# A change to a kernel

A Trainium2 kernel in raw Bass. Each change is traced through the code before it is run; then its result is given, and at the end why.

## The inputs

From the reference program:

~~~python
D_MODEL = 1024
BATCH = 1
SEQ = 1024
DEPTH = 1
CHUNK = 64
NORM_EPS = 1e-6
HG_HEADS = 4
HG_DK = 128
HG_DV = 128
HG_KEY = HG_HEADS * HG_DK
HG_VAL = HG_HEADS * HG_DV
GLA_HEADS = 4
GLA_DK = 64
GLA_DV = 128
GLA_KEY = GLA_HEADS * GLA_DK
GLA_VAL = GLA_HEADS * GLA_DV
GLA_RANK = 16
GLA_TAU = 16.0
ML_HEADS = 4
ML_DK = 64
ML_DV = 128
ML_KEY = ML_HEADS * ML_DK
ML_VAL = ML_HEADS * ML_DV
CONV_K = 4
D_MIX = HG_VAL + GLA_VAL + ML_VAL
SEGMENTS = (
    ("hg_q", HG_KEY), ("hg_f", HG_KEY), ("hg_i", HG_VAL), ("hg_z", HG_VAL),
    ("gla_q", GLA_KEY), ("gla_k", GLA_KEY), ("gla_v", GLA_VAL), ("gla_a", GLA_RANK), ("gla_z", GLA_VAL),
    ("ml_q", ML_KEY), ("ml_k", ML_KEY), ("ml_v", ML_VAL), ("ml_i", ML_HEADS), ("ml_f", ML_HEADS),
    ("ml_o", ML_VAL), ("ml_z", ML_VAL),
)
N_IN = (3 * HG_KEY + HG_VAL) - HG_KEY + HG_VAL + (2 * GLA_KEY + 2 * GLA_VAL + GLA_RANK) + (2 * ML_KEY + 3 * ML_VAL + 2 * ML_HEADS)
_first_inputs = first_inputs
RET_HEADS = 4
def setup_inputs(seed=0):
    out = dict(first_inputs(seed))
    for name, value in second_inputs(seed + 1).items():
        if name != "x":
            out[name + "_2"] = value
    for name, value in third_inputs(seed + 2).items():
        if name != "x":
            out[name + "_3"] = value
    return out
def setup_inputs(seed=0):
    import zlib
    import numpy as np
    out = dict(_drawn_inputs(seed))
    spreads = {}
    factors = {}
    for name, (base, spread) in spreads.items():
        noise = np.random.default_rng([zlib.crc32(name.encode()), seed]).standard_normal(out[name].shape)
        drawn = base * np.exp(spread * noise) if base else spread * noise
        out[name] = jnp.asarray(drawn.astype(out[name].dtype))
    for name, factor in factors.items():
        out[name] = (out[name] * factor).astype(out[name].dtype)
    return out
~~~

## The kernel

This version passes the check below. Parts that the changes do not touch are left out, as marked.

~~~python
from contextlib import ExitStack
import numpy as np
import concourse.bass as bass
from concourse import mybir
from concourse.alu_op_type import AluOpType as ALU
ACT = mybir.ActivationFunctionType
F32 = mybir.dt.float32
F32R = mybir.dt.float32r
U32 = mybir.dt.uint32
P = 128
T = 1024
D = 1024
KD = D // P
C = 128
NCH = T // C
# ... lines 16 to 74 left out
class TokenScales:
    def __init__(self, core, st, g1, g2, x, parked, park):
        self.core, self.g1, self.g2, self.x, self.parked, self.park = core, g1, g2, x, parked, park
        self.acc, self.sq = st.sb("acc", [P, 2, T]), st.sb("sq", [P, 2, T])
# ... lines 79 to 81 left out
        self.gains_step, self.squared, self.summed, self.totalled, self.var_step, self.var_ready, self.rooted = (
            st.sem(n) for n in ("gains_step", "squared", "summed", "totalled", "var_step", "var_ready", "rooted"))
# ... lines 84 to 87 left out
        core = self.core
# ... lines 89 to 94 left out
    def square(self, act, e, added):
# ... lines 96 to 99 left out
        act.activation(dst, self.x[:, e, :], ACT.Square).then_inc(self.squared, 1)
    def sum(self, dve, e):
        g, sq, acc = self.core.gains[:, 0, e:e + 1], self.sq[:, e % 2, :], self.acc
        dve.wait_ge(self.squared, e + 1)
# ... lines 104 to 106 left out
        else:
            dve.wait_ge(self.summed, e)
            dve.tensor_tensor(acc[:, 0, :], acc[:, 0, :], sq, ALU.add)
            dve.scalar_tensor_tensor(acc[:, 1, :], sq, g, acc[:, 1, :], ALU.mult, ALU.add).then_inc(self.summed, 1)
    def add_up(self, pe):
# ... lines 112 to 117 left out
        pe.wait_ge(self.squared, KD)
# ... lines 119 to 135 left out
def norm_and_first_tile(core, name, x, halves, stream, out, parked, loads=()):
    ring = 4
    with Stage(core.nc, name) as st:
# ... lines 139 to 142 left out
        cut = (even_cut, odd_cut)
        def cut_h(eng, k):
            eng.wait_ge(rounded, k + 1)
            eng.tensor_tensor(halves[1][:, k, :], h[:, k % ring, :], halves[0][:, k, :], ALU.subtract).then_inc(cut[k % 2], 1)
# ... lines 147 to 175 left out
        def _(dve):
            spread_tokens(dve, diag[:, :, :], core.ident[:, :], core.scales[:, 1, :]).then_inc(spread_ready, 1)
            dve.wait_ge(spread_done, 1)
            for k in range(KD):
                if k >= ring:
                    dve.wait_ge(cut[k % 2], (k - ring) // 2 + 1)
# ... lines 182 to 187 left out
        self.core, self.x, self.gain, self.diag, self.scale = core, x, gain, st.sb("diag", [P, NCH, C]), pair(core, 2)
# ... lines 189 to 193 left out
        for half in range(2):
# ... lines 195 to 235 left out
def rms_norm(core, name, src, gain, dst, eps=NORM_EPS, park=None, halves=None, stream=None, loads=()):
    with Stage(core.nc, name) as st:
        sq, acc = st.sb("sq", [P, 2, T]), st.sb("acc", [P, T])
        std, diag = st.sb("std", [P, NCH]), st.sb("diag", [P, NCH, C])
        (squared, added, summed, rooted, inverted, spread_ready, spread_done, normed, parked, rounded, cut, side_loaded) = (
            st.sem(n) for n in ("squared", "added", "summed", "rooted", "inverted", "spread_ready",
# ... lines 242 to 245 left out
        def _(sp):
# ... lines 247 to 251 left out
            if park is not None:
                for k in range(KD):
                    sp.dma_start(park[k * P:(k + 1) * P, :], src[:, k, :]).then_inc(parked, 16)
# ... lines 255 to 262 left out
        def _(act):
            act.activation(acc[:, :], src[:, 0, :], ACT.Square).then_inc(squared, 1)
            for k in range(1, KD):
                if k >= 3:
                    act.wait_ge(added, k - 2)
                act.activation(sq[:, k % 2, :], src[:, k, :], ACT.Square).then_inc(squared, 1)
            act.wait_ge(summed, 1)
            act.activation(std[:, :], total, ACT.Sqrt, bias=core.const(eps)).then_inc(rooted, 1)
            if halves:
                for k in range(KD):
                    act.wait_ge(normed, k + 1)
                    act.activation(halves[0][:, k, :], sq[:, k % 2, :], ACT.Copy).then_inc(rounded, 1)
# ... lines 275 to 286 left out
        def _(dve):
            for k in range(1, KD):
                dve.wait_ge(squared, k + 1)
                if k >= 2:
                    dve.wait_ge(added, k - 1)
                dve.tensor_tensor(acc[:, :], acc[:, :], sq[:, k % 2, :], ALU.add).then_inc(added, 1)
# ... lines 293 to 297 left out
            for k in range(KD + 1):
                if k < KD:
                    if halves and k >= 2:
                        dve.wait_ge(cut, k - 1)
                    dve.scalar_tensor_tensor(sq[:, k % 2, :] if halves else dst[:, k, :], src[:, k, :], core.col(gain, k),
                                             rstd, ALU.mult, ALU.mult).then_inc(normed, 1)
                if halves and k:
                    dve.wait_ge(rounded, k)
                    dve.tensor_tensor(halves[1][:, k - 1, :], sq[:, (k - 1) % 2, :], halves[0][:, k - 1, :],
                                      ALU.subtract).then_inc(cut, 1)
class Stream:
    RING = 2
    def __init__(self, st, wt, y_hi, y_lo):
# ... lines 311 to 314 left out
        self.rounded, self.cut, self.done, self.passed = (st.sem(n) for n in ("w_rounded", "w_cut", "w_done", "w_passed"))
    def load(self, sp, k, u=0, per=0):
        fixed = isinstance(u, int)
        if not fixed or k >= self.RING:
            sp.wait_ge(self.cut, u * per + (k + 1 - self.RING))
        at = (u * per + k) * P if fixed else sp.snap(u * (per * P) + k * P)
        src = self.wt[at:at + P, :] if fixed else self.wt[bass.ds(at, P), :]
        sp.dma_start(self.w[:, k % self.RING, :], src).then_inc(self.loaded[k % self.RING], 16)
    def cut_tile(self, pool, k, u=0, per=0):
        s = k % self.RING
        w, hi, lo = self.w[:, s, :], self.w_hi[:, s, :], self.w_lo[:, s, :]
        if not isinstance(u, int) or k >= self.RING:
            pool.wait_ge(self.done, u * (4 * per) + 4 * (k + 1 - self.RING))
# ... lines 328 to 330 left out
        pool.tensor_tensor(lo, w, hi, ALU.subtract).then_inc(self.cut, 1)
# ... lines 332 to 341 left out
        for half in range(2):
# ... lines 343 to 349 left out
    def multiply_part(self, pe, out, k, part, halves, y_cut=None):
        nk = KD // 2
        for n, (half, ky, t, w, y, start, stop) in enumerate(self.passes(k % self.RING, halves, nk, part)):
            if n == 0:
                pe.wait_ge(self.cut, k + 1)
# ... lines 355 to 357 left out
        ins.then_inc(self.done, 2)
    def multiply_two(self, pe, out, k, u, per, begin, end, halves, kept):
        todo = [(part, p) for part in range(2) for p in self.passes(k % self.RING, halves, KD // 2, part)]
        for n, (part, (half, _, t, w, y, start, stop)) in enumerate(todo):
            if not begin <= n < end:
                continue
            if n == 0:
                pe.wait_ge(self.cut, u * per + (k + 1))
# ... lines 366 to 368 left out
            if stop:
                ins.then_inc(self.done, 1)
    def multiply(self, pe, out, k, u=0, per=0, begin=0, end=48, free=None, y_cut=None, halves=None):
        for n, (half, ky, t, w, y, start, stop) in enumerate(self.passes(k % self.RING, halves or (self.y_hi, self.y_lo))):
            if not begin <= n < end:
                continue
            if n == 0:
                pe.wait_ge(self.cut, u * per + (k + 1))
# ... lines 377 to 384 left out
            if stop:
                ins.then_inc(self.done, 2)
        return ins
class Fill:
    def __init__(self, core, st, stream, pair_n, base, before, kinds, places, ring=2):
        self.core, self.stream, self.out, self.slots = core, stream, pair(core, pair_n), 2 * ring
# ... lines 391 to 401 left out
    def begin(self, act):
        for s in self.stored:
            act.sem_inc(s, 16)
    def keep(self, act, u, n):
        i, half, s = n // 2, n % 2, n % self.slots
# ... lines 407 to 409 left out
        wait_alone(act, self.stream.done, u * (4 * self.per) + (4 * (self.first + i) + 2 * half + 2), self.passed)
# ... lines 411 to 418 left out
    def end(self, act, units):
        for s in range(self.slots):
            act.wait_ge(self.stored[s], units * (32 * self.n // self.slots) + 16)
def joined_projection(core, name, stream, base, halves, gates, first, others, dst, back, gain):
    with Stage(core.nc, name) as st:
# ... lines 424 to 460 left out
        def _(dve):
            residual.spread(dve)
            for e in range(KD):
# ... lines 464 to 467 left out
                dve.wait_ge(stream.done, 4 * (base + e + 1))
# ... lines 469 to 510 left out
class LowerBound:
# ... lines 512 to 516 left out
    def begin(self, dve):
        dve.tensor_tensor(self.e[:, :], self.logits, self.logits, ALU.subtract).then_inc(self.shifted, 1)
# ... lines 519 to 528 left out
class Gates:
    H = 4
    def __init__(self, core, st, stream, w_a2, gl, rows_dram, room, scratch):
        self.core, self.stream, self.w_a2, self.gl, self.rows_dram = core, stream, w_a2, gl, rows_dram
# ... lines 533 to 555 left out
    def activate(self, act):
        core, step = self.core, Chain(act, self.act_step)
        act.wait_ge(self.stream.done, 4)
# ... lines 559 to 576 left out
    def combine(self, dve, freed):
        core, gl, H = self.core, self.gl, self.H
        step = Chain(dve, self.dve_step)
        dve.wait_ge(self.stream.done, 4)
# ... lines 581 to 607 left out
        for n in range(2):
            dve.wait_ge(self.gsoftened, n + 1)
            step(dve.tensor_tensor(gl[:, n, :], gl[:, n, :], self.gmag[:, n, :], ALU.subtract))
            step(dve.tensor_scalar(gl[:, n, :], gl[:, n, :], 1.0 / 16.0, None, ALU.mult))
def hg_branch(core, stream, d, gl, level_mask, fill_kinds, fill_places, parts, y, room):
# ... lines 613 to 618 left out
    with Stage(core.nc, "hg") as st:
# ... lines 620 to 625 left out
        ktok, sq, vT = qs[:, 0, :], qs[:, 1, :], att
        S = {n: st.sem(n) for n in (
            "mask_loaded", "evacuated", "unit_free", "qk_ready", "gate_ready", "log_ready", "expo_ready", "expd",
            "factors", "level_done", "att_kept", "v_turned", "v_kept", "keys_turned", "keys_kept", "update_done",
            "state_ready", "out_done", "squared", "mean_done", "rooted", "dve_step", "passed")}
        A, B = [pair(core, 0), pair(core, 1)], pair(core, 2)
# ... lines 632 to 635 left out
        def done(u, t):
# ... lines 637 to 648 left out
        def _(pe):
            gates.multiply(pe)
            with pe.Fori(0, units) as u:
# ... lines 652 to 658 left out
                pe.wait_ge(S["unit_free"], u + 1)
# ... lines 660 to 698 left out
                pe.wait_ge(S["squared"], u + 1)
                for half in range(2):
                    t = slice(half * 512, half * 512 + 512)
                    ins = pe.matmul(B[:, t], core.mean_p[:, :], sq[:, t], start=True, stop=True)
                ins.then_inc(S["mean_done"], 1)
                fill.advance(pe, u, *span["mean"])
        @block.scalar
        def _(act):
            fill.begin(act)
# ... lines 708 to 710 left out
            with act.Fori(0, units) as u:
                act.wait_ge(stream.done, done(u, 0))
                act.activation(b[:, :], A[1], ACT.Sigmoid, bias=core.col_at("hg_f", u)).then_inc(S["evacuated"], 1)
                act.wait_ge(stream.done, done(u, 1))
# ... lines 715 to 717 left out
                for e in range(LEVELS):
                    act.wait_ge(S["expo_ready"], u * NE + (e + 1))
                    act.activation(ex[:, e % 2, :], ex[:, e % 2, :], ACT.Exp).then_inc(S["expd"], 1)
                    if e == 0:
                        act.wait_ge(stream.done, done(u, 2))
                        act.activation(vT[:, :], A[1], ACT.Identity, bias=core.col_at("hg_i", u)) \
                            .then_inc(S["evacuated"], 1)
                        act.wait_ge(stream.done, done(u, 3))
# ... lines 726 to 740 left out
                act.activation(sq, A[0], ACT.Square).then_inc(S["squared"], 1)
                fill.keep_parts(act, u, *span["out"])
                act.wait_ge(S["mean_done"], u + 1)
# ... lines 744 to 746 left out
            fill.end(act, units)
        @block.vector
        def _(dve):
            steps = 2 + (NCH - 3) + 1 + 2
            bound.begin(dve)
            bound.finish(dve)
            gates.combine(dve, ((S["unit_free"], 1), (fill.kept, 2)))
# ... lines 754 to 756 left out
            def exponents(l):
# ... lines 758 to 760 left out
                ref = be[:, :, m - 1:m].to_broadcast([P, T // (2 * m), m])
                dve.tensor_tensor(ee, ref, be, ALU.subtract)
                dve.tensor_tensor(eo, bo, ref, ALU.subtract).then_inc(S["expo_ready"], 1)
            def keep(n, u):
                wait_alone(dve, S["level_done"], u * (LEVELS + 1) + (n + 1), S["passed"])
                src, dst = chunks(A[n % 2]), chunks(att[:, :])
                if n == 0:
                    ins = dve.tensor_tensor(dst, src, per_chunk(core.ident[:, :]), ALU.mult)
                else:
                    ins = dve.copy_predicated(dst, bits(level_mask[:, n - 1, :]), src)
                ins.then_inc(S["att_kept"], 1)
                dve.wait_ge(S["att_kept"], u * (LEVELS + 1) + (n + 1))
            with dve.Fori(0, units) as u:
# ... lines 774 to 796 left out
                last = chunks(b[:, :])[:, :, C - 1:C].to_broadcast([P, NCH, C])
                dve.tensor_tensor(chunks(ex[:, 0, :]), last, chunks(b[:, :]), ALU.subtract).then_inc(S["expo_ready"], 1)
# ... lines 799 to 814 left out
                dve.tensor_tensor(yo, yo, ks[:, 0, :], ALU.mult).then_inc(S["unit_free"], 1)
                step.ends(steps)
def gla_branch(core, stream, base, source, gl, level_mask, fill_kinds, fill_places, parts, y):
# ... lines 818 to 821 left out
    with Stage(core.nc, "gla") as st:
# ... lines 823 to 829 left out
        ktok, sq, vT = qs[:, 0, :], qs[:, 1, :], att
        S = {n: st.sem(n) for n in (
            "unit_free", "qk_ready", "expo_ready", "expd", "factors", "level_done", "att_kept", "v_turned", "v_kept",
            "keys_turned", "keys_kept", "update_done", "state_ready", "out_done", "squared", "mean_done", "rooted",
            "dve_step", "passed")}
        A, B = [pair(core, 0), pair(core, 1)], pair(core, 2)
# ... lines 836 to 839 left out
        def _(sp):
# ... lines 841 to 851 left out
            sp.wait_ge(S["unit_free"], 2)
# ... lines 853 to 859 left out
        def _(pe):
            with pe.Fori(0, units) as u:
                begin, end = span["start"]
                fill.advance(pe, u, begin, end // 2)
                pe.wait_ge(S["unit_free"], u + 1)
# ... lines 865 to 869 left out
                fill.advance(pe, u, end // 2, end)
# ... lines 871 to 907 left out
                for sub in range(nsub):
                    pe.wait_ge(S["squared"], u * nsub + (sub + 1))
                    if sub:
                        pe.wait_ge(S["rooted"], u * nsub + sub)
                    for half in range(2):
                        t = slice(half * 512, half * 512 + 512)
                        ins = pe.matmul(B[:, t], core.mean_p[:, :], sq[:, t], start=True, stop=True)
                    ins.then_inc(S["mean_done"], 1)
                    fill.advance(pe, u, *span[f"mean{sub}"])
        @block.scalar
        def _(act):
            fill.begin(act)
            act.sem_inc(fill.kept, 2)
            with act.Fori(0, units) as u:
# ... lines 922 to 937 left out
                for sub in range(nsub):
                    act.wait_ge(S["out_done"], u * nsub + (sub + 1))
                    if sub:
                        act.wait_ge(S["mean_done"], u * nsub + sub)
                    act.activation(sq, A[sub], ACT.Square).then_inc(S["squared"], 1)
# ... lines 943 to 947 left out
                act.wait_ge(S["mean_done"], u * nsub + nsub)
                act.activation(ks[:, nsub - 1, :], B, ACT.Sqrt, bias=core.const(NORM_EPS)).then_inc(S["rooted"], 1)
                fill.keep_parts(act, u, *span["mean1"])
            fill.end(act, units)
        @block.vector
        def _(dve):
            steps = 1 + (NCH - 3) + 1 + 3 * nsub - 1
            dve.memset(qs[:, :, :], 0.0)
            dve.memset(ks[:, :, :], 0.0).then_inc(S["unit_free"], 1)
            def exponents(l):
# ... lines 958 to 960 left out
                ref = be[:, :, m - 1:m].to_broadcast([P, T // (2 * m), m])
                dve.tensor_tensor(ee, ref, be, ALU.subtract)
                dve.tensor_tensor(eo, bo, ref, ALU.subtract).then_inc(S["expo_ready"], 1)
            def keep(n, u):
                wait_alone(dve, S["level_done"], u * (LEVELS + 1) + (n + 1), S["passed"])
                for sub in range(nsub):
                    src, dst = chunks(A[sub]), chunks(att[:, sub, :])
                    if n == 0:
                        ins = dve.tensor_tensor(dst, src, per_chunk(core.ident[:, :]), ALU.mult)
                    else:
                        ins = dve.copy_predicated(dst, bits(level_mask[:, n - 1, :]), src)
                ins.then_inc(S["att_kept"], 1)
                dve.wait_ge(S["att_kept"], u * (LEVELS + 1) + (n + 1))
            with dve.Fori(0, units) as u:
# ... lines 975 to 995 left out
                last = chunks(b[:, :])[:, :, C - 1:C].to_broadcast([P, NCH, C])
                dve.tensor_tensor(chunks(ex[:, 0, :]), last, chunks(b[:, :]), ALU.subtract).then_inc(S["expo_ready"], 1)
# ... lines 998 to 1019 left out
                ins.then_inc(S["unit_free"], 1)
                step.ends(steps)
def stream_projection(core, name, stream, base, y, back, dst, halves=None, border=None):
    with Stage(core.nc, name) as st:
# ... lines 1024 to 1029 left out
        def _(sp):
            for k in range(KD if back is not None else 0):
# ... lines 1032 to 1058 left out
        def _(dve):
            for k in range(KD):
                dve.wait_ge(y_rounded, k + 1)
                dve.tensor_tensor(halves[1][:, k, :], y[:, k, :], halves[0][:, k, :], ALU.subtract).then_inc(y_cut, 1)
            if back is not None:
# ... lines 1064 to 1066 left out
            for e in range(KD):
                if border and e:
                    scales.sum(dve, e - 1)
                dve.wait_ge(stream.done, 4 * (base + e + 1))
# ... lines 1071 to 1073 left out
def mlstm_branch(core, stream, base, source, rows_dram, x_park, y, x, y_ml):
# ... lines 1075 to 1079 left out
    with Stage(core.nc, "ml") as st:
# ... lines 1081 to 1091 left out
        sq, vT, ktok = brep, att, flat(state[:, :, :])
        S = {n: st.sem(n) for n in (
            "y_rounded", "y_cut", "unit_free", "columns_turned", "columns_kept", "conv_done", "silu_done", "qk_ready", "v_turned",
            "v_kept", "expo_ready", "expd", "prod_done", "att_ready", "keys_turned", "keys_kept", "update_done", "state_ready",
            "out_done", "gated", "den_read", "squared", "mean_done", "powered", "rooted", "diag_ready", "spread_done", "added", "dve_step")}
        A, B, F = [pair(core, 0), pair(core, 1)], pair(core, 2), pair(core, 3)
# ... lines 1098 to 1102 left out
        def _(sp):
            def tile(n):
                return source[n * P:(n + 1) * P, :]
            def inputs(u):
# ... lines 1107 to 1114 left out
                for sub in range(nsub):
                    h = u * nsub + sub
                    sp.dma_start(brep[:, sub, :], rows_dram[h:h + 1, :].to_broadcast([P, T])).then_inc(rows_loaded[u], 16)
                    sp.dma_start(qdec[rows(sub), :], rows_dram[4 * H + h:4 * H + h + 1, :].to_broadcast([64, T])) \
                        .then_inc(rows_loaded[u], 16)
                if u:
                    sp.wait_ge(S["unit_free"], u + 1)
# ... lines 1122 to 1136 left out
        def _(pool):
            for k in range(KD):
                pool.wait_ge(S["y_rounded"], k + 1)
                pool.tensor_tensor(stream.y_lo[:, k, :], y[:, k, :], stream.y_hi[:, k, :], ALU.subtract).then_inc(S["y_cut"], 1)
# ... lines 1141 to 1143 left out
        def _(pe):
            def fill(u, part):
                for n in range(ends[part], ends[part + 1]):
                    i = u * tiles + n // 16
                    stream.multiply(pe, F, base + i, begin=n % 16 * 3, end=n % 16 * 3 + 3, free=(S["added"], 2 * i + 1),
# ... lines 1149 to 1154 left out
            for u in range(units):
                fill(u, 0)
                pe.wait_ge(S["unit_free"], u + 1)
# ... lines 1158 to 1198 left out
                for sub in range(nsub):
                    pe.wait_ge(S["squared"], u * nsub + (sub + 1))
                    for c in range(NCH):
                        n = M0 + sub * NCH + c
                        ins = pe.matmul(B[:, n:n + 1], sq[:, sub, c * C:c * C + C], core.mean_p[:, 0:1], start=True, stop=True)
                ins.then_inc(S["mean_done"], 1)
# ... lines 1205 to 1213 left out
        def _(act):
            for e in range(KD):
                act.activation(stream.y_hi[:, e, :], y[:, e, :], ACT.Copy).then_inc(S["y_rounded"], 1)
            for u in range(units):
# ... lines 1218 to 1226 left out
                for sub in range(nsub):
                    act.wait_ge(S["gated"], u * nsub + (sub + 1))
                    act.activation(sq[:, sub, :], og[:, sub, :], ACT.Square).then_inc(S["squared"], 1)
# ... lines 1230 to 1232 left out
        def _(dve):
            steps = 2 * 3 + nsub + nsub + 1 + (NCH - 2) + 4 + nsub
            dve.memset(pre[:, :, 0:3], 0.0).then_inc(S["unit_free"], 1)
            dve.sem_inc(S["added"], 2)
            dve.wait_ge(S["unit_free"], 1)
            def add(u, n):
# ... lines 1239 to 1242 left out
                dve.wait_ge(stream.done, 4 * (base + i) + 2 * (half + 1))
                dve.tensor_tensor(x[:, i, t], F[:, t], x[:, i, t], ALU.add).then_inc(S["added"], 1)
            for u in range(units):
                step = Chain(dve, S["dve_step"], u * steps)
                def column(n, sub, width):
                    h = u * nsub + sub
                    return colv[:, n, :, h:h + 1].to_broadcast([P, NCH, width])
# ... lines 1250 to 1264 left out
                for sub in range(nsub):
                    a = chunks(att[:, sub, :])
                    step(dve.tensor_tensor(a, chunks(brep[:, sub, :]), column(0, sub, C), ALU.subtract))
# ... lines 1268 to 1313 left out
                dve.wait_ge(S["mean_done"], u + 1)
# ... lines 1315 to 1330 left out
                ins.then_inc(S["unit_free"], 1)
                add(u, 7)
                step.ends(steps)
def narrow_projection(core, name, stream, base, y, dst, border):
    nk = KD // 2
    with Stage(core.nc, name) as st:
# ... lines 1337 to 1366 left out
        def _(dve):
            for k in range(nk):
                dve.wait_ge(y_rounded, k + 1)
                dve.tensor_tensor(halves[1][:, k, :], y[:, k, :], halves[0][:, k, :], ALU.subtract).then_inc(y_cut, 1)
            scales.gains(dve)
            for e in range(KD):
                if e:
                    scales.sum(dve, e - 1)
                dve.wait_ge(stream.done, 4 * base + 2 * (e + 1))
# ... lines 1376 to 1398 left out
RH, RDK, RDV = 4, 256, 512
# ... lines 1400 to 1442 left out
def retention_branch(core, stream, d):
    order = ["q0", "q1", "k0", "k1", "v0", "v1", "v2", "v3", "g0", "g1", "g2", "g3"]
    nt, units, NV = len(order), RH, RDV // P
    with Stage(core.nc, "ret") as st:
# ... lines 1447 to 1449 left out
        v = core.xT[:, 4:8, :].rearrange("p a t -> p (a t)").rearrange("p (c n d) -> p c n d", c=NCH, n=NV)
        g, o = st.sb("g", [P, NV, T]), st.sb("o", [P, NV, T])
        att = st.sb("att", [P, T])
        ktok = st.sb("ktok", [P, NCH, RDK])
        R = st.sb("R", [P, 2, 2 * RDV])
        vT = R
        turn = ktok[:, :, :].rearrange("p c d -> p (c d)").rearrange("p (a t) -> p a t", a=2)
        sq = v[:, :, :, :].rearrange("p c n d -> p (c n d)").rearrange("p (n t) -> p n t", n=NV)
        S = {n: st.sem(n) for n in (
            "tables", "evacuated", "v_turned", "v_kept", "unit_free", "roped", "prod_done", "att_ready", "q_decayed",
            "keys_turned", "keys_kept", "update_done", "r_ready", "out_done", "o_kept", "mean_done", "centred",
            "squared", "var_done", "rooted", "o_ready", "stored", "dve_step", "passed")}
        A, B = pair(core, 0), [pair(core, 2), pair(core, 3)]
        fill = Fill(core, st, stream, 1, 0, nt, [(ACT.Sigmoid, None)] * (2 * KD // units),
                    places(d["gate_park"], 2 * KD // units))
        tiles = nt + fill.n
        cut = [8, 24]
        per_chunk_parts = (cut[1] - cut[0]) // NCH
        block = st.block()
        @block.sync
        def _(sp):
            sp.dma_start(rope[:, :, :].rearrange("p a t -> p (a t)"), d["c_rope"]).then_inc(S["tables"], 16)
            sp.dma_start(tab[:, :, :, :].rearrange("p a h t -> p (a h t)"), d["c_ret"]).then_inc(S["tables"], 16)
            stream.load_units(sp, 0, tiles, units)
        @block.gpsimd
        def _(pool):
            stream.cut_units(pool, 0, tiles, units)
        @block.tensor
        def _(pe):
            with pe.Fori(0, units) as u:
                pe.wait_ge(S["unit_free"], u + 1)
                for t, what in enumerate(order):
                    if t >= 2:
                        pe.wait_ge(S["evacuated"], u * nt + (t - 1))
                    if t:
                        stream.multiply(pe, B[t % 2], t, u, tiles)
                    if t and order[t - 1][0] == "v":
                        n = int(order[t - 1][1])
                        pe.wait_ge(S["evacuated"], u * nt + t)
                        if n:
                            pe.wait_ge(S["v_kept"], u * NV + n)
                        for c in range(NCH):
                            ins = pe.transpose(A[:, c * C:c * C + C], vT[:, n % 2, c * C:c * C + C], core.ident[:, :])
                        ins.then_inc(S["v_turned"], 1)
                pe.wait_ge(S["v_kept"], u * NV + NV)
                pe.wait_ge(S["roped"], u * 2 + 2)
# ... lines 1496 to 1506 left out
                fill.advance(pe, u, 0, cut[0])
# ... lines 1508 to 1510 left out
                for c in range(NCH):
# ... lines 1512 to 1518 left out
                        ins.then_inc(S["update_done"], 1)
                    fill.advance(pe, u, cut[0] + c * per_chunk_parts, cut[0] + (c + 1) * per_chunk_parts)
                    if c >= 2:
                        pe.wait_ge(S["o_kept"], u * NCH + (c - 1))
                    if c >= 1:
                        pe.wait_ge(S["r_ready"], u * (NCH - 1) + c)
                    for j in range(NV):
                        dst = A[:, (c % 2) * 512 + j * P:(c % 2) * 512 + (j + 1) * P]
                        ins = pe.matmul(dst, v[:, c, j, :], att[:, cs], start=True, stop=(c == 0))
                        if c >= 1:
                            for i in range(2):
# ... lines 1530 to 1540 stand in the diff
                    ins.then_inc(S[done], 1)
                    fill.advance(pe, u, begin, end)
                stream.multiply(pe, B[0], tiles, u, tiles)
        @block.scalar
        def _(act):
            fill.begin(act)
            act.sem_inc(fill.kept, 2)
            with act.Fori(0, units) as u:
                for t, what in enumerate(order):
                    act.wait_ge(stream.done, u * (4 * tiles) + (4 * t + 4))
                    src, n = B[t % 2], int(what[1])
                    if what[0] == "v":
                        ins = act.activation(vT[:, n % 2, :], src, ACT.Copy)
                    elif what[0] == "g":
                        ins = act.activation(g[:, n, :], src, ACT.Silu)
                    else:
                        ins = act.activation((q if what[0] == "q" else k)[:, n, :], src, ACT.Copy)
                    ins.then_inc(S["evacuated"], 1)
                    if order[t - 1][0] == "v":
                        n = int(order[t - 1][1])
                        act.wait_ge(S["v_turned"], u * NV + (n + 1))
                        act.activation(v[:, :, n, :], chunks(A), ACT.Copy).then_inc(S["v_kept"], 1)
                for i in range(2):
                    wait_alone(act, S["keys_turned"], u * 2 + (i + 1), S["passed"])
                    act.activation(ktok[:, :, i * P:(i + 1) * P], chunks(B[i]), ACT.Copy,
                                   scale=core.col_at("zeta", u)).then_inc(S["keys_kept"], 1)
                fill.keep_parts(act, u, 0, cut[0])
                for c in range(NCH):
                    if c == (16 - cut[0]) // per_chunk_parts - 1:
                        fill.keep(act, u, 1)
                    act.wait_ge(S["out_done"], u * NCH + (c + 1))
# ... lines 1572 to 1579 stand in the diff
                at = [act.snap(u * (NV * P) + j * P) for j in range(NV)]
                act.wait_ge(S["o_ready"], u + 1)
                for j in range(NV):
                    act.dma_start(d["o_park"][bass.ds(at[j], P), :], o[:, j, :]).then_inc(S["stored"], 16)
                act.wait_ge(S["stored"], u * (16 * NV) + 16 * NV)
            fill.end(act, units)
        @block.vector
        def _(dve):
            per = 2 * 2 + 2
            dve.sem_inc(S["unit_free"], 1)
            dve.wait_ge(S["tables"], 32)
            with dve.Fori(0, units) as u:
                step = Chain(dve, S["dve_step"], u * per)
                for n, x in enumerate((q, k)):
# ... lines 1594 to 1598 left out
                    dve.tensor_tensor(x[:, 0, :], x[:, 0, :], turn[:, 0, :], ALU.subtract)
# ... lines 1600 to 1602 left out
                dve.tensor_tensor(chunks(att[:, :]), chunks(A),
                                  tab[:, 0, bass.ds(u, 1), :].to_broadcast([P, NCH, C]), ALU.mult) \
                    .then_inc(S["att_ready"], 1)
                qc = q[:, :, :].rearrange("p a (c t) -> p (a c) t", t=C)
                dve.tensor_tensor(qc, qc, tab[:, 1, bass.ds(u, 1), :].to_broadcast([P, 2 * NCH, C]), ALU.mult) \
                    .then_inc(S["q_decayed"], 1)
                for c in range(NCH - 1):
                    dve.wait_ge(S["update_done"], u * (NCH - 1) + (c + 1))
                    if c == 0:
                        ins = dve.tensor_copy(R[:, 1, :], B[0])
                    else:
                        dve.wait_ge(S["out_done"], u * NCH + c)
                        ins = dve.scalar_tensor_tensor(R[:, (c + 1) % 2, :], R[:, c % 2, :],
                                                       core.col_at("gamma_chunk", u), B[c % 2], ALU.mult, ALU.add)
# ... lines 1617 to 1624 stand in the diff
                    ins = dve.scalar_tensor_tensor(o[:, j, :], o[:, j, :], core.col_at("ret_gn", u * NV + j),
                                                   att[:, :], ALU.mult, ALU.mult)
                step(ins)
                dve.tensor_tensor(o[:, :, :], o[:, :, :], g[:, :, :], ALU.mult).then_inc(S["o_ready"], 1)
                dve.wait_ge(S["o_ready"], u + 1)
                dve.sem_inc(S["unit_free"], 1)
                step.ends(per)
def gated_products(core, stream, base, sg, g_loaded, gates, first):
    def load(sp, e, added):
        if e >= 2:
            sp.wait_ge(added, e - 1)
        sp.dma_start(sg[:, e % 2, :], gates[(first + e) * P:(first + e + 1) * P, :]).then_inc(g_loaded[e % 2], 16)
    def add(dve, e, out, dst, accumulate, gated, added):
        s = e % 2
        dve.wait_ge(g_loaded[s], 16 * (e // 2) + 16)
        dve.wait_ge(stream.done, 4 * (base + e + 1))
# ... lines 1641 to 1647 left out
def gated_projection(core, name, stream, base, y, gates, first, dst, back, gain):
    with Stage(core.nc, name) as st:
# ... lines 1650 to 1686 left out
        def _(dve):
            for k in range(KD):
                dve.wait_ge(y_rounded, k + 1)
                dve.tensor_tensor(stream.y_lo[:, k, :], y[:, k, :], stream.y_hi[:, k, :], ALU.subtract).then_inc(y_cut, 1)
# ... lines 1691 to 1697 left out
def convolve(core, dve, pad, acc, u, taken, base, begin=0, end=CW):
    for j in range(begin, end):
# ... lines 1700 to 1708 left out
    if end == CW:
# ... lines 1710 to 1712 left out
def conv_and_projection(core, stream, first_tile, base, uT, conv_park, o_dram, gates, mixed):
    nt, ring = 3, 4
    with Stage(core.nc, "conv") as st:
# ... lines 1716 to 1741 left out
        def _(pool):
# ... lines 1743 to 1750 left out
            for k in range(KD):
# ... lines 1752 to 1754 left out
                pool.tensor_tensor(stream.y_lo[:, k, :], mixed[:, k, :], stream.y_hi[:, k, :], ALU.subtract).then_inc(y_cut, 1)
# ... lines 1756 to 1770 left out
        def _(act):
            for u in range(KD):
                for t, (dst, fn) in enumerate(((sig, ACT.Sigmoid), (val, ACT.Copy), (gate, ACT.Silu))):
                    n = nt * u + t
                    act.wait_ge(stream.done, 4 * (first_tile + n + 1))
# ... lines 1776 to 1787 left out
        def _(dve):
            per = CW + 1
            def conv(u, begin, end):
                acc = uT[:, u, :], odd[:, :]
                convolve(core, dve, pads[:, u % ring, :], acc, u, taken, u * per, begin, end)
                if end == CW:
# ... lines 1794 to 1809 left out
def conv_norm_and_projection(core, stream, base, uT, conv_park, o_dram, gates, mixed):
    with Stage(core.nc, "cnorm") as st:
# ... lines 1812 to 1814 left out
        (mean_done, centred, squared, summed, rooted, scaled, activated, inverted, y_rounded, y_cut, gated, added,
         gate_loaded) = (st.sem(n) for n in (
             "mean_done", "centred", "squared", "summed", "rooted", "scaled", "activated", "inverted", "y_rounded",
             "y_cut", "gated", "added", "gate_loaded"))
        mean, power = pair(core, 2), pair(core, 3)
        rstd, sq = mean, stage
# ... lines 1821 to 1844 left out
        def _(pe):
# ... lines 1846 to 1849 left out
            ins.then_inc(mean_done, 1)
            for e in range(2):
                stream.multiply(pe, pair(core, e), base + e, y_cut=y_cut if e == 0 else None)
            for k in range(KD):
                pe.wait_ge(squared, k + 1)
                for half in range(2):
                    t = slice(half * 512, half * 512 + 512)
                    ins = pe.matmul(power[:, t], core.mean_d[:, :], sq[:, k % 2, t], start=(k == 0), stop=(k == KD - 1))
# ... lines 1858 to 1862 left out
        def _(act):
# ... lines 1864 to 1867 left out
            for k in range(KD):
                act.wait_ge(centred, k + 1)
                if k >= 2:
                    act.wait_ge(summed, k - 1)
                act.activation(sq[:, k % 2, :], uT[:, k, :], ACT.Square).then_inc(squared, 1)
# ... lines 1873 to 1878 left out
        def _(dve):
            for k in range(KD):
                dve.wait_ge(y_rounded, k + 1)
                dve.tensor_tensor(stream.y_lo[:, k, :], stage[:, k % 2, :], stream.y_hi[:, k, :], ALU.subtract).then_inc(y_cut, 1)
            dve.wait_ge(mean_done, 1)
            for k in range(KD):
                dve.tensor_tensor(uT[:, k, :], uT[:, k, :], mean, ALU.subtract).then_inc(centred, 1)
# ... lines 1886 to 1958 left out
def stick_breaking_branch(core, stream, base, y, sb_park, xz_park, gate_park, y_park):
# ... lines 1960 to 1962 left out
    with Stage(core.nc, "sb") as st:
# ... lines 1964 to 1970 left out
        S = {n: st.sem(n) for n in (
            "unit_free", "v_turned", "v_kept", "q_scaled", "z_done", "mag_ready", "softened", "keep_ready",
# ... lines 1973 to 1982 left out
        def _(sp):
            def load(dst, sem, at):
                src = sb_park[at:at + P, :] if isinstance(at, int) else sb_park[bass.ds(at, P), :]
                sp.dma_start(dst, src).then_inc(sem, 16)
# ... lines 1987 to 1992 left out
            with sp.Fori(1, units) as u:
# ... lines 1994 to 2000 left out
                sp.wait_ge(S["unit_free"], u + 1)
# ... lines 2002 to 2004 left out
            sp.wait_ge(S["unit_free"], units + 1)
# ... lines 2006 to 2011 left out
        def _(pe):
            with pe.Fori(0, units) as u:
                pe.wait_ge(S["unit_free"], u + 1)
# ... lines 2015 to 2056 left out
        def _(act):
            act.preload_act_table_set("natural_log_exp_and_others")
            fill.begin(act)
# ... lines 2060 to 2081 left out
            fill.end(act, units)
        @block.vector
        def _(dve):
            dve.memset(zeros[:, :], 0.0)
            dve.memset(diag[:, :, :], 0.0).then_inc(S["unit_free"], 1)
            per = 2 * NS
            with dve.Fori(0, units) as u:
# ... lines 2089 to 2091 left out
                for n in range(NS + 1):
                    if n < NS:
# ... lines 2094 to 2100 left out
                        step(dve.scalar_tensor_tensor(keep[:, sub, lo:T], neg[:, sub, lo:T], 0.0, soft[:, sub, lo:T],
                                                      ALU.min, ALU.subtract))
# ... lines 2103 to 2119 left out
                dve.tensor_tensor(yo, yo, O, ALU.mult).then_inc(S["unit_free"], 1)
                step.ends(per)
def ssd_gates(core, stream, base, rows_dram, cols, ct, btok, cb):
    H = SSH
    with Stage(core.nc, "ssdgate") as st:
# ... lines 2125 to 2167 left out
        def _(act):
# ... lines 2169 to 2173 left out
            act.wait_ge(stream.done, 4 * (base + 2))
# ... lines 2175 to 2178 left out
            act.wait_ge(stream.done, 4 * (base + 3))
# ... lines 2180 to 2186 left out
        def _(dve):
            step = Chain(dve, dve_step)
            dve.wait_ge(stream.done, 4 * (base + 1))
# ... lines 2190 to 2199 left out
            last = chunks(cs[:, :])[:, :, C - 1:C].to_broadcast([H, NCH, C])
            dve.tensor_tensor(chunks(de[:, :]), last, chunks(cs[:, :]), ALU.subtract).then_inc(cs_ready, 1)
# ... lines 2202 to 2217 left out
def ssd_branch(core, stream, base, xz_park, rows_dram, cols, ct, btok, cb, y, y_park, gate_park, out_park):
    units, H = 8, SSH
    colv = cols[:, :].rearrange("p (n c h) -> p n c h", n=3, c=NCH)
    with Stage(core.nc, "ssd") as st:
# ... lines 2222 to 2239 left out
        A, F, X, U = (pair(core, n) for n in range(4))
# ... lines 2241 to 2246 left out
        def _(sp):
# ... lines 2248 to 2257 left out
            def load_rows(u, n, dst, sem):
                for sub in range(2):
                    r = n * H + u * 2 + sub
                    sp.dma_start(dst[:, sub, :], rows_dram[r:r + 1, :].to_broadcast([P, T])).then_inc(sem, 16)
# ... lines 2262 to 2310 left out
        def _(pool):
            for u in range(units):
                if u % 4 == 0:
                    for k in range(3):
                        pool.wait_ge(y_rounded, u + k + 1)
                        pool.tensor_tensor(y_lo[:, k, :], raw[u // 4][:, k, :], y_hi[:, k, :], ALU.subtract).then_inc(y_cut, 1)
                stream.cut_tile(pool, base + stream.RING - 1 + u)
        @block.tensor
        def _(pe):
# ... lines 2320 to 2325 left out
            def fill(u, begin, end):
                if u % 4 == 0 and begin == 0 and end:
                    pe.wait_ge(y_cut, u + 4)
                stream.multiply_two(pe, F, base + u, 0, 0, begin, end, (y_hi, y_lo), (kept, 4 * u + 1))
# ... lines 2330 to 2358 left out
        def _(act):
# ... lines 2360 to 2381 left out
            def keep(u, n):
                half = n % 2
                act.wait_ge(gated, 4 * u + n + 1)
                act.wait_ge(stream.done, 4 * (base + u) + n + 1)
# ... lines 2386 to 2410 left out
        def _(dve):
# ... lines 2412 to 2428 left out
            def spread(u, n, sub, width):
                return colv[:, n, :, u * 2 + sub:u * 2 + sub + 1].to_broadcast([P, NCH, width])
# ... lines 2431 to 2466 left out
            def cut_last(b):
                dve.wait_ge(y_rounded, 4 * b + 4)
                dve.tensor_tensor(y_lo[:, 3, :], raw[b][:, 3, :], y_hi[:, 3, :], ALU.subtract).then_inc(y_cut, 1)
# ... lines 2470 to 2498 left out
def rwkv_branch(core, stream, w_up, lo, F, y_park, gate_park, sb_park):
# ... lines 2500 to 2503 left out
    with Stage(core.nc, "rw") as st:
# ... lines 2505 to 2515 left out
        S = {n: st.sem(n) for n in (
            "up_loaded", "y_stored", "evacuated", "unit_free", "raw_free", "mixed", "silu_done", "low_done", "low_kept",
            "kk_raw", "squared", "normed", "rooted", "bonus_in", "bonus_done", "cum_ready", "expd", "factors", "turned", "tok_ready",
            "prods", "prods2", "kept", "level_a", "y_done", "y_kept", "xyx", "x_ready", "w_done", "w_kept",
            "u_done", "u_kept", "sa_done", "sa_ready", "m_done", "m_ready", "out_done", "out_kept",
            "mean_done", "centred", "sq2", "var_done", "rooted2", "dve_step", "passed",
# ... lines 2522 to 2539 left out
        def _(sp):
# ... lines 2541 to 2546 left out
            with sp.Fori(1, units) as u:
# ... lines 2548 to 2550 left out
                sp.wait_ge(S["unit_free"], u + 1)
# ... lines 2552 to 2554 left out
            sp.wait_ge(S["unit_free"], units + 1)
# ... lines 2556 to 2558 left out
        def _(pe):
# ... lines 2560 to 2572 left out
            with pe.Fori(0, units) as u:
# ... lines 2574 to 2587 left out
                pe.wait_ge(S["squared"], u + 1)
# ... lines 2589 to 2685 left out
                block_sum(core.mean_head[:, :], lw, PB).then_inc(S["mean_done"], 1)
                fill.advance(pe, u, TAIL, TAIL + 8)
                pe.wait_ge(S["sq2"], u + 1)
                block_sum(core.mean_head[:, :], cum, PC).then_inc(S["var_done"], 1)
                fill.advance(pe, u, TAIL + 8, 16 * fill.n)
        @block.scalar
        def _(act):
            fill.begin(act)
            act.sem_inc(fill.kept, 2)
            act.wait_ge(stream.done, 4)
# ... lines 2696 to 2698 left out
            with act.Fori(0, units) as u:
                for t in range(nt):
                    act.wait_ge(stream.done, u * (4 * per_unit) + 4 * (RW_UNIT + t + 1))
# ... lines 2702 to 2709 left out
                act.activation(tmp[:, :], kk, ACT.Square).then_inc(S["squared"], 1)
# ... lines 2711 to 2745 left out
                act.wait_ge(S["centred"], u + 1)
                act.activation(cum, lw, ACT.Square).then_inc(S["sq2"], 1)
                act.wait_ge(S["var_done"], u + 1)
# ... lines 2749 to 2769 left out
        def _(dve):
            for a in (at[:, :], ak[:, :], ab[:, :, :], ar[:, :, :]):
                dve.memset(a, 0.0)
            dve.memset(raw[:, 0:1], 0.0).then_inc(S["unit_free"], 1)
            dve.wait_ge(S["unit_free"], 1)
            dve.wait_ge(S["lo_raw"], 1)
            dve.tensor_tensor(bonus, raw[:, 0:T], raw[:, 1:], ALU.subtract).then_inc(S["lo_shifted"], 1)
# ... lines 2777 to 2783 left out
            with dve.Fori(0, units) as u:
# ... lines 2785 to 2861 left out
                dve.wait_ge(S["mean_done"], u + 1)
                dve.tensor_tensor(lw, lw, PB, ALU.subtract).then_inc(S["centred"], 1)
# ... lines 2864 to 2868 left out
                dve.tensor_tensor(yo, yo, lw, ALU.mult).then_inc(S["unit_free"], 1)
# ... lines 2870 to 2987 left out
def build(nc, d, out, index, blocks=(1, 2, 3)):
    core = Core()
    core.nc, core.index = nc, index
    Stage.ended, Stage.cleared = [], []
    with ExitStack() as ctx:
        core.ps = ctx.enter_context(nc.psum_tensor("ps", [P, 8 * 512], F32))
        core.xT = ctx.enter_context(nc.sbuf_tensor("xT", [P, KD, T], F32))
        core.cols = ctx.enter_context(nc.sbuf_tensor("cols_sb", list(d["cols"].shape), F32))
        core.col = lambda name, n: core.cols[:, index[name] + n:index[name] + n + 1]
        core.col_at = lambda name, n: core.cols[:, bass.ds(n + index[name], 1)]
        core.const = lambda v: core.col(v, 0)
        core.scales = ctx.enter_context(nc.sbuf_tensor("token_scales", [P, 2, NCH], F32))
        core.gains = ctx.enter_context(nc.sbuf_tensor("border_gains", [P, 2, KD], F32))
        borders = ctx.enter_context(Stage(nc, "borders"))
        core.x_parked = [borders.sem(f"x{n}_parked") for n in range(2)]
        names = ["ident", "ones", "mean_d", "mean_p", "mean_v", "tri"]
        tiles = {n: ctx.enter_context(nc.sbuf_tensor("c_" + n + "_sb", [P, P], F32)) for n in names}
        core.ident, core.ones, core.mean_d, core.mean_p, core.mean_v, core.tri = (tiles[n] for n in names)
# ... lines 3006 to 3036 left out
~~~

## The check

Each version is built for the chip and then run in the instruction-level simulator with its race detector on. The run must end, and the outputs must be finite and agree with the reference within bounds. A version can fail by a data race, a semaphore race, a deadlock, NaN or inf, wrong values, a read of memory that it has not written, or a refusal by the build. The simulator fills memory that was never written with NaN and refuses most reads of bytes that still belong to an earlier tile.

## Change 1, to the kernel above

~~~diff
--- before.py
+++ after.py
@@ -1530,11 +1530,12 @@
                                 ins = pe.matmul(dst, R[:, c % 2, i * RDV + j * P:i * RDV + (j + 1) * P],
                                                 q[:, i, cs], start=False, stop=(i == 1))
                     ins.then_inc(S["out_done"], 1)
-                for src, ready, n, done, begin, end in ((o, "o_kept", NCH, "mean_done", cut[1], 40),
-                                                    (sq, "squared", 1, "var_done", 40, 4 * 16)):
-                    pe.wait_ge(S[ready], u * n + n)
+                pe.wait_ge(S["o_kept"], u * NCH + NCH)
+                for src, done, begin, end in ((o, "mean_done", cut[1], 40), (sq, "var_done", 40, 4 * 16)):
                     for half in range(2):
                         for j in range(NV):
+                            if src is sq and half == 0 and j == 0:
+                                pe.wait_ge(S["squared"], u * NV + NV)
                             ins = pe.matmul(A[:, half * 512:half * 512 + 512], core.mean_v[:, :],
                                             src[:, j, half * 512:half * 512 + 512],
                                             start=(j == 0), stop=(j == NV - 1))
@@ -1572,8 +1573,9 @@
                     src = A[:, (c % 2) * 512:(c % 2) * 512 + 512].rearrange("p (n t) -> p n t", n=NV)
                     act.activation(o[:, :, c * C:c * C + C], src, ACT.Copy).then_inc(S["o_kept"], 1)
                 fill.keep_parts(act, u, 16, 40)
-                act.wait_ge(S["centred"], u + 1)
-                act.activation(sq, o[:, :, :], ACT.Square).then_inc(S["squared"], 1)
+                for j in range(NV):
+                    act.wait_ge(S["centred"], u * NV + (j + 1))
+                    act.activation(sq[:, j, :], o[:, j, :], ACT.Square).then_inc(S["squared"], 1)
                 act.wait_ge(S["var_done"], u + 1)
                 act.activation(att[:, :], A, ACT.Sqrt, bias=core.const(LN_EPS)).then_inc(S["rooted"], 1)
                 fill.keep_parts(act, u, 40, 4 * 16)
@@ -1617,8 +1619,8 @@
                     ins.then_inc(S["r_ready"], 1)
                     dve.wait_ge(S["r_ready"], u * (NCH - 1) + (c + 1))
                 dve.wait_ge(S["mean_done"], u + 1)
-                dve.tensor_tensor(o[:, :, :], o[:, :, :], A.unsqueeze(1).to_broadcast([P, NV, T]), ALU.subtract) \
-                    .then_inc(S["centred"], 1)
+                for j in range(NV):
+                    dve.tensor_tensor(o[:, j, :], o[:, j, :], A, ALU.subtract).then_inc(S["centred"], 1)
                 dve.wait_ge(S["rooted"], u + 1)
                 step(dve.reciprocal(att[:, :], att[:, :]))
                 for j in range(NV):
~~~

### Trace

1. The diff, hunk by hunk.
 - PE: the tuple loop loses `ready` and `n`. The `o_kept` wait moves ahead of the loop. The `squared` wait moves inside and asks for `u * NV + NV`. Buffers are `o`, `sq` (a view of `v`) and `A` (pair 0).
 - ACT: one `Square` over `o[:, :, :]` becomes four over `o[:, j, :]` into `sq[:, j, :]`. Each waits for `centred` at `u * NV + (j + 1)` and increments `squared`.
 - DVE: one subtract with a broadcast of `A` becomes four on `o[:, j, :]`, each incrementing `centred`.

2. Constants. `RDV = 512` and `P = 128`, so `NV = 4`, and `units = RH = 4`. `o` is [128, 4, 1024]. `v` is [128, 8, 4, 128], that is 4096 elements per partition, and `sq` views the same 4096 as [4, 1024]. `sq[:, j, :]` therefore covers elements 1024j to 1024j+1023, and the four slices tile the old output exactly.

3. Hunk 1, the mean pass. `pe.wait_ge(S["o_kept"], u * NCH + NCH)` now stands before the tuple loop. The old first trip waited for `u * n + n` with n = NCH, the same number: 8 for u=0, 16 for u=1, 32 for u=3. ACT increments `o_kept` once per chunk, 8 per unit. No instruction stands between the moved wait and the first mean matmul, so the overwrite of `A` still follows the last ACT copy out of `A`.

4. Does the inner condition ever select the variance trip? `src is sq` compares Python objects. `sq` is built once by `rearrange` in the branch body, and the tuple holds that same object. On the mean trip `src` is `o`, a different object, so no wait is emitted. On the variance trip it fires at half 0, j 0, before the first matmul with `start=True`. One wait per unit results, for 4, 8, 12, 16. The later matmuls of both halves follow it in PE's program order, so half 1 is covered too.

5. Increments against waits for `squared`. ACT adds 1 at each of four activations: after u=0 the value is 4, after u=1 it is 8, at the end 16. PE at u=0 needs 4, which requires every slice. The value cannot reach 4 from three completions, because the next unit's squares lie beyond `act.wait_ge(S["var_done"], u + 1)`, which PE signals only after its own wait. One engine does all the increments visible here.

6. Increments against waits for `centred`. DVE adds 4 per unit. At u=0 ACT waits for 1, 2, 3, 4; at u=2 for 9, 10, 11, 12; at u=3 for 13 to 16. The Trainium skill's PSUM page says the VectorE queue is strict FIFO and that engine-attached updates fire on completion, so value 4u+j+1 means slice j has been written. Could DVE run into the next unit's subtracts early? It stops at `dve.wait_ge(S["rooted"], u + 1)`, which ACT increments after `var_done`, hence after every `centred` wait of that unit.

7. PSUM banks. The four subtracts each read all of `A`, banks 0 and 1 for 1024 fp32 columns. Could PE start the variance into bank 0 while subtract 3 still reads it? PE needs `squared` at 4u+4; the fourth square needs `centred` at 4u+4; that increment is attached to subtract 3. All reads of `A` have ended. In the meantime PE runs `fill.advance(pe, u, cut[1], 40)`, and `Fill` was built with `pair_n` 1, apart from pair 0. ACT's squares touch only SBUF. ACT reads `A` again only after `var_done`. The bank pair stays with one engine at a time.

8. SBUF overlap between ACT and DVE, which is new: DVE may write `o[:, j + 1, :]` while ACT reads `o[:, j, :]`. These are elements 1024(j+1) on against 1024j to 1024j+1023, disjoint. ACT writes only `sq`, which lies in `v` (`core.xT`), never in `o`. Each subtract is in place on identical patterns, one element to one element, as a single instruction.

9. Does any reader of `v` outlive the first square? PE reads `v` in the chunk loop, `v[:, c, j, :]`. The first square waits for `centred`, which waits for `mean_done`, on a matmul issued after all chunk work. The TensorE page says matmuls start and complete in program order, so those reads are over. `fill.keep_parts(act, u, 16, 40)` still stands ahead of the first wait.

10. Later DVE reads of `o`. The final `scalar_tensor_tensor(o[:, j, :], o[:, j, :], ...)` reads what the subtracts wrote on the same engine. The Vector page warns that the DRAIN does not make such a read safe. The path here is subtract 3, `centred`, fourth square, `squared`, variance, `var_done`, Sqrt, `rooted`, then the DVE wait. Subtracts 0 to 2 are each waited for by their own square. The same path ends ACT's reads of `o` before DVE overwrites it.

11. Is `Chain` disturbed? `per = 2 * 2 + 2`; neither the old subtract nor the new ones go through `step`, so the count toward `step.ends(per)` is unchanged.

12. Operands. DVE gets two [128, 1024] inputs, one SBUF and one PSUM, output SBUF fp32, all starting at partition 0. Only one tensor input is in PSUM, as the PSUM page requires. `A` without `unsqueeze` is [P, T] and matches `o[:, j, :]`; PE and ACT already index it as two-dimensional. ACT's `sq[:, j, :]` is an ordinary slice already used as `src[:, j, ...]` by PE. No tile is added.

13. Names. PE's `n` is no longer rebound, and the trailing `stream.multiply(pe, B[0], tiles, u, tiles)` does not use it. The added `j` in ACT and DVE hides no tensor; `k`, `q`, `o` and `g` keep their meaning, and later `j` loops rebind it.

14. Deadlock and cross-unit order. The chain is `mean_done`, four `centred`, four `squared`, `var_done`, `rooted`, with no backward edge; PE's fill between the passes keeps its place and quota. The next unit's writes of `v` by ACT come after `var_done`, so PE has finished reading `sq`. The omitted lines of this branch cannot be checked for other users of `centred` or `squared`; the printed ones show none.

15. Weighing. No fault appears on any schedule. The riskiest new access is DVE's fourth read of `A` against PE's variance write into the same banks, closed by `pe.wait_ge(S["squared"], u * NV + NV)` through the fourth `centred` wait. The arithmetic is the same per element. The forecast is that the run ends with matching outputs.

Verdict before the run: it passes the check (chance of passing: 95 in 100).

### Result

The version passed the check.

## Why change 1 passed

A near version failed with a data race:

~~~text
PsumBankConflict: PSUM bank conflict (core 0): PE WRITE(ps) and the earlier DVE READ(ps) both use PSUM bank 0, partitions 0-31, and nothing orders them: the earlier instruction is DVE instruction #631 and engine PE is only synchronized with DVE instructions through #628.
Prior Instruction I-6813 : DVE TensorTensor out=[dt.float32@ret_o_set+3072:[[4096, 128], [1, 1024]]] in=[dt.float32@ret_o_set+3072:[[4096, 128], [1, 1024]], dt.float32@ps_set:[[4096, 128], [1, 1024]]] op=AluOpType.subtract  update:S[ret_centred]++1
[cut]
~~~

From that version to this one:

~~~diff
--- before.py
+++ after.py
@@ -1478,4 +1478,5 @@
         def _(pe):
             with pe.Fori(0, units) as u:
+                pe.wait_ge(S["unit_free"], u + 1)
                 for t, what in enumerate(order):
                     if t >= 2:
@@ -1534,6 +1535,6 @@
                     for half in range(2):
                         for j in range(NV):
-                            if src is sq and half == 0:
-                                pe.wait_ge(S["squared"], u * NV + (j + 1))
+                            if src is sq and half == 0 and j == 0:
+                                pe.wait_ge(S["squared"], u * NV + NV)
                             ins = pe.matmul(A[:, half * 512:half * 512 + 512], core.mean_v[:, :],
                                             src[:, j, half * 512:half * 512 + 512],
~~~

The riskiest point is the PSUM pair `A` between the two passes. Each of the four DVE subtracts reads all of `A`, banks 0 and 1, while the variance pass overwrites it from its first matmul. `pe.wait_ge(S["squared"], u * NV + NV)` stands before that matmul. The fourth `squared` increment needs the fourth `centred`, which the last subtract makes, so every read of `A` has ended. It also means all four slices of `sq` are written before either half reads them.

The near version waited for `u * NV + (j + 1)` before each j of half 0. It also lacked `pe.wait_ge(S["unit_free"], u + 1)` at the head of the unit, which the message does not concern: by the next unit PE has waited for all four squares, so it is synchronized past #631. At j = 0 that proves only the first subtract and square. The matmul then wrote all 128 partitions of bank 0 while later subtracts could still read it. The message shows this: PE was synchronized with DVE through #628, and the conflicting read is #631, three later. Its output offset 3072 is 3 * 1024, slice j = 3.

The deciding rule is in the message, an unordered use of one bank and quadrant. The Trainium skill's PSUM page agrees and calls such an overlap a hardware error. In the kernel before the change, a single subtract fed a single Square, so one `squared` increment covered every read.

The trace in hindsight. The forecast was right. Step 7 decided it: the fourth square needs the fourth `centred`, attached to the last subtract, so PE's variance write follows all reads of `A`. Step 15 named that same access and line as the riskiest, and the near version's message confirms it. Step 14 left open whether omitted lines use `centred` or `squared`; the pass shows no such conflict in the simulator. No second fault was named.

To carry over. When one producer instruction is split into slices whose every piece reads the whole PSUM tile, check that the next write to that tile waits for the last slice's count, even if its own input needs only the first slice.
